# A change to a kernel

A Trainium2 kernel in raw Bass. Each change is traced through the code before it is run; then its result is given, and at the end why.

## The inputs

From the reference program:

~~~python
D_MODEL = 2048
BATCH = 1
SEQ = 512
DEPTH = 1
DEC_BATCH = 8
DEC_SEQ = 1
PAST_LEN = 4096
PAGE_SIZE = 128
GLA_HEADS = 4
GLA_KEY_W = D_MODEL // 2
GLA_VAL_W = D_MODEL
GLA_DK = GLA_KEY_W // GLA_HEADS
GLA_DV = GLA_VAL_W // GLA_HEADS
GLA_RANK = 16
GLA_GATE_NORM = 16.0
GLA_CHUNK = 64
GMLP_W = D_MODEL // 2
GMLP_GROUPS = 4
GMLP_DG = GMLP_W // GMLP_GROUPS
GMLP_CHUNK = 128
N_MEM = 256
XA_HEADS = 4
XA_W = D_MODEL // 2
XA_DH = XA_W // XA_HEADS
N_BRANCH = 3
PEER_HEADS = 8
PEER_KEY_DIM = 256
PEER_HALF = PEER_KEY_DIM // 2
N_KEYS = 128
N_EXPERTS = N_KEYS * N_KEYS
PEER_TOPK = 16
PEER_BLOCK = 128
EPS = 1e-6
IN_SIZES = (GLA_KEY_W, GLA_KEY_W, GLA_VAL_W, GLA_VAL_W, GLA_RANK, GMLP_W, GMLP_W, XA_W, N_BRANCH * D_MODEL)
IN_COLS = GLA_KEY_W * 2 + GLA_VAL_W * 2 + GLA_RANK + GMLP_W * 2 + XA_W + N_BRANCH * D_MODEL
kernel_name = "hybrid_gla_gmlp_peer_decode_step"
~~~

The reference program's inputs, by name, type and shape:

~~~text
x_prompt: float32 [1, 512, 2048]
x_sample: float32 [8, 1, 2048]
mem_prompt: float32 [1, 256, 2048]
state_gla: float32 [1, 8, 4, 256, 512]
cache_mem_k: float32 [1, 8, 256, 4, 256]
cache_mem_v: float32 [1, 8, 256, 4, 256]
norm_mix_g: float32 [1, 2048]
w_in: float32 [1, 2048, 15376]
b_gate: float32 [1, 6144]
w_alpha_up: float32 [1, 16, 1024]
b_alpha: float32 [1, 1024]
gla_norm_g: float32 [1, 2048]
gmlp_ln_g: float32 [1, 1024]
gmlp_ln_b: float32 [1, 1024]
gmlp_w_s: float32 [1, 4, 128, 128]
gmlp_b_s: float32 [1, 4, 128]
mem_norm_g: float32 [1, 2048]
w_mem_kv: float32 [1, 2048, 2048]
w_br_gla: float32 [1, 2048, 2048]
w_br_gmlp: float32 [1, 1024, 2048]
w_br_xattn: float32 [1, 1024, 2048]
w_out: float32 [1, 2048, 2048]
norm_ffn_g: float32 [1, 2048]
peer_w_q: float32 [1, 2048, 2048]
peer_sub_k1: float32 [1, 8, 128, 128]
peer_sub_k2: float32 [1, 8, 128, 128]
peer_u: float32 [1, 16384, 2048]
peer_v: float32 [1, 16384, 2048]
norm_final_g: float32 [2048]
~~~

## The kernel

This version passes the check below. Parts that the changes do not touch are left out, as marked.

~~~python
from contextlib import ExitStack
from dataclasses import dataclass
import numpy as np
import concourse.bass as bass
from concourse import mybir
from concourse.alu_op_type import AluOpType as ALU
ACT = mybir.ActivationFunctionType
AX = mybir.AxisListType
F32 = mybir.dt.float32
F32R = mybir.dt.float32r
U32 = mybir.dt.uint32
P = 128
D = 2048
KT = D // P
TP = 512
TS = 8
TN = TP + TS
MEM = 256
EPS = 1e-6
HEADS = 4
DK = 256
DV = 512
RANK = 16
CH = 128
NCH = TP // CH
SUB = 32
GATE_NORM = 16.0
CLAMP = float(np.exp(40.0))
# ... lines 29 to 41 left out
GP = 2 * CH
WA = GP + TS
WB = GP
HALF = WA // 2
WZ = WA + WB
N_MEM0 = 0
N_XQ = 16
N_Q = N_XQ + 8
N_K = N_Q + 8
N_V = N_K + 8
N_LOW = N_V + 16
N_GU = N_LOW + 1
N_GV = N_GU + 8
N_R = N_GV + 8
N_G = N_R + 16
N_BA = N_G + 48
N_BC = N_BA + 16
N_BB = N_BC + 8
N_OUT = N_BB + 8
N_WQ = N_OUT + 16
N_END = N_WQ + 16
N_U0 = N_R + 12
N_UNITS = N_U0 + 4 * TS
N_UEND = N_END + NU
C_MIX, C_FFN, C_MEM, C_BG, C_BA, C_GLA = 0, 16, 32, 48, 96, 104
NCOLS = 120
SBUF0 = 16512
# ... lines 69 to 77 stand in the diff
    b: int
    w: int
    units: int
# ... lines 81 to 85 left out
    def samples(self):
        return self.b == 0
GA = Group(0, WA, 3, 0, 0, 0, 0)
GB = Group(1, WB, 2, 3, 2, HEADS, WA)
def unit(u):
    return (CH, slice(u * CH, (u + 1) * CH)) if u < 2 else (TS, slice(GP, WA))
def mixer_kernel(nc, ins, outs):
    ctx = ExitStack()
    with ctx:
        def sb(name, shape, dt, at):
            return nc.alloc_sbuf_tensor_at("sb_" + name, shape, dt, offset=SBUF0 + at)
        def sem(name):
            return ctx.enter_context(nc.semaphore(name))
        def dram(name, shape):
            return nc.dram_tensor("dram_" + name, shape, F32).ap()
        ident = sb("ident", [P, P], F32, 0)
        ones = sb("ones", [P, P], F32, 512)
        tri = sb("tri", [P, P], F32, 1024)
        pcols = sb("pcols", [P, NCOLS], F32, 1536)
# ... lines 105 to 114 left out
        R_RAW = 9344
        raw = sb("raw", [P, 3, D], F32, R_RAW)
        R_M = R_RAW + 3 * 8192
        R_SM = R_M + 97792
        R_P = R_SM + 3808
# ... lines 120 to 131 left out
        bra = sb("bra", [P, KT, WA], F32, R_M)
        state = sb("state", [P, 8, DV], F32, R_M + 16896)
        bcum = sb("bcum", [P, 8, GP], F32, R_M + 33280)
        gx = bcum
        gy = sb("gy", [P, 8, GP], F32, R_M + 41472)
        qe = sb("qe", [P, 8, CH], F32, R_M + 41472)
        kd = sb("kd", [P, 8, CH], F32, R_M + 45568)
        eb = sb("eb", [P, 8, CH], F32, R_M + 49664)
        ki = sb("ki", [P, 2, 8, CH], F32, R_M + 53760)
        kdtok = sb("kdtok", [P, 1024], F32, R_M + 61952)
        w_up = sb("w_up", [RANK, 1024], F32, R_M + 61952)
        scores_t = sb("scores_t", [P, HEADS, CH], F32, R_M + 66048)
# ... lines 144 to 147 left out
        vtok = sb("vtok", [P, D], F32, R_M + 86528)
        norm_a = sb("norm_a", [P, HEADS, CH], F32, R_M + 94720)
        low = sb("low", [RANK, GP], F32, R_M + 94720)
        keep = sb("keep", [P, GP], F32, R_M + 96768)
# ... lines 152 to 161 left out
        os_ = sb("os_", [P, KT, TS], F32, R_SM + 1280)
        sqs = sb("sqs", [P, KT, TS], F32, R_SM + 1792)
        norm_s = sb("norm_s", [P, HEADS, TS], F32, R_SM + 2304)
# ... lines 165 to 169 left out
        qk = sb("qk", [P, HEADS, TS], F32, R_P + 67072)
# ... lines 171 to 175 left out
        rs = bra[:, :, GP:WA]
# ... lines 177 to 201 left out
        x1 = sb("x1", [P, KT, WA], F32, R_M)
        h2 = sb("h2", [P, KT, WA], F32, R_M + 16896)
        stage = [sb("stage0", [P, D], F32, R_M + 33792), sb("stage1", [P, D], F32, R_M + 41984)]
# ... lines 205 to 211 stand in the diff
        sc = [sb("sc0", [P, PH, 2, NK], F32, R_P + 57344), sb("sc1", [P, PH, 2, NK], F32, R_P + 49152),
              sb("sc_s", [P, PH, 2, NK], F32, R_P + 49152),
              sb("sc2", [P, PH, 2, NK], F32, R_M + 75264), sb("sc3", [P, PH, 2, NK], F32, R_RAW + 16384)]
        R_S = R_P + 65536
# ... lines 216 to 225 left out
        sums = sb("sums", [P, 16], F32, R_S + 4928)
# ... lines 227 to 254 left out
        squares = sb("squares", [P, D], F32, R_RAW + 8192)
        htok2 = sb("htok2", [TS, D], F32, R_RAW)
        psum = ctx.enter_context(nc.psum_tensor("psum", [P, 8, 512], F32))
# ... lines 258 to 261 left out
        state_dram = dram("state", [P, 8, DV])
# ... lines 263 to 276 left out
        out_ready = sem("out_ready")
        evac_done = sem("evac_done")
        z_stored = [sem(f"z_stored{i}") for i in range(4)]
        squares_ready = sem("squares_ready")
        SQUARES_GLA, SQUARES_Y = 6, 11
        sums_ready = sem("sums_ready")
        spread_ready = sem("spread_ready")
        root_in = sem("root_in")
        root_out = sem("root_out")
        ROOTS_GLA, ROOTS_SP, ROOTS_X1, ROOTS_Y = (3, 7), (6, 12), (9, 14), 15
        normed = sem("normed")
# ... lines 288 to 317 left out
        low_loaded = sem("low_loaded")
        up_ready = sem("up_ready")
        up_read = sem("up_read")
        gx_ready = sem("gx_ready")
        gy_ready = sem("gy_ready")
        bcum_ready = sem("bcum_ready")
        chunk_loaded = sem("chunk_loaded")
        eb_ready = sem("eb_ready")
        qe_ready = sem("qe_ready")
        kd_in = sem("kd_in")
        kd_exp = sem("kd_exp")
        kd_ready = sem("kd_ready")
        sub_in = sem("sub_in")
        sub_exp = sem("sub_exp")
        sub_ready = sem("sub_ready")
        sub_scored = sem("sub_scored")
        sc_ready = sem("sc_ready")
        rows_turned = sem("rows_turned")
        rows_tok = sem("rows_tok")
        kd_turned = sem("kd_turned")
        kd_tok = sem("kd_tok")
        o_ready = sem("o_ready")
        o_summed = sem("o_summed")
        o_normed = sem("o_normed")
        o_read = sem("o_read")
        kv_ready = sem("kv_ready")
        kv_read = sem("kv_read")
        state_done = sem("state_done")
        state_stored = sem("state_stored")
        vc_loaded = sem("vc_loaded")
        rc_loaded = sem("rc_loaded")
        st_in = [sem(f"st_in{i}") for i in range(2)]
        st_out = [sem(f"st_out{i}") for i in range(2)]
# ... lines 351 to 356 left out
        os_ready = sem("os_ready")
# ... lines 358 to 363 left out
        stage_stored = [sem("stage_stored0"), sem("stage_stored1")]
# ... lines 365 to 423 left out
        def products(pe, slot, acts, kts, w0, bank, ntok, ready=None):
# ... lines 425 to 443 left out
        def place_b(n):
            return BLOCKS_B.index(n)
        def raw_use_b(k):
            return RAW_A[k % 3] + k // 3 + 1
        def load_b(sp, k):
            if k >= len(BLOCKS_B):
                return
            if k < 3:
# ... lines 452 to 465 stand in the diff
            last.then_inc(out_ready, 1)
        PLAIN = [(N_MEM0, N_XQ, ACT.Copy, MEM), (N_XQ, N_LOW, ACT.Copy, WA), (N_LOW, N_GU, ACT.Copy, WA),
                 (N_GU, N_GV, ACT.Gelu, WA), (N_GV, N_R, ACT.Gelu, WA), (N_R, N_R + 4, ACT.Silu, WZ), (N_R + 4, N_R + 8, ACT.Silu, WZ), (N_R + 8, N_U0, ACT.Silu, WZ),
                 (N_U0, N_G, ACT.Silu, WZ),
# ... lines 470 to 511 left out
        def row_of(rows, s, half=0):
# ... lines 513 to 908 left out
        def pe_project(pe):
            for n0, n1, func, ntok in PLAIN:
# ... lines 911 to 946 left out
                    seg_loop(pe, n0 + ATT_MAX, n1, body)
                    continue
# ... lines 949 to 977 stand in the diff
            return range(g.c0, g.c0 + 2)
# ... lines 979 to 991 stand in the diff
            for c in chunks(g)[:-1]:
                sp.wait_ge(kd_ready, c + 1)
                sp.wait_ge(sub_ready, 4 * c + 4)
                sp.wait_ge(qe_ready, c + 2)
                load_chunk(sp, c + 1, ((qc, N_Q, 8), (kc, N_K, 8)), chunk_loaded)
# ... lines 997 to 1004 stand in the diff
                sp.dma_start(dst[:], z[n:n + k, :, t0:t0 + CH].rearrange("n p t -> p n t")).then_inc(loaded, 16)
        def rc_of(c):
            return bra[:, :, cols(c)]
        def pool_gla(pool):
            for k in range(2):
                pool.wait_ge(st_out[k], 16 * TS * HEADS // 2)
            pool.wait_ge(st_read, TS * HEADS)
            pool.wait_ge(evac_done, N_BA)
# ... lines 1013 to 1015 left out
            nc.gpsimd.memset(keep[:].rearrange("p (c t) -> p c t", t=CH)[:, :, 0:1], 0.0).then_inc(pool_made, 1)
            pool.wait_ge(bcum_ready, 1)
            for c in chunks(GA):
                b = bcum[:, :, cols(c)]
                if c > 0:
                    pool.wait_ge(kd_turned, c)
# ... lines 1022 to 1042 stand in the diff
                    pe.wait_ge(sub_ready, 4 * c + i + 1)
                    if i == 0 and c > 0:
                        pe.wait_ge(sc_ready, c)
# ... lines 1046 to 1066 left out
                for h in range(HEADS):
                    for j in range(4):
                        at = psum[:, h, j * P:(j + 1) * P]
# ... lines 1070 to 1076 left out
                for f in range(8):
                    if f >= 2:
                        pe.wait_ge(kv_read, 8 * c + f - 1)
                    nc.tensor.matmul(psum[:, 5 + f % 2, :], kdtok[:, f * P:(f + 1) * P],
                                     vtok[:, (f // 2) * DV:(f // 2 + 1) * DV], start=True, stop=True).then_inc(kv_ready, 1)
                pe.wait_ge(squares_ready, SQUARES_GLA + c + 2)
                pe.wait_ge(root_in, ROOTS_GLA[g.b] + c + 1)
                for h in range(HEADS):
                    for j in range(4):
                        last = nc.tensor.matmul(psum[:, 7, h * CH:(h + 1) * CH], ones[:], vc[:, 4 * h + j, :],
# ... lines 1087 to 1097 stand in the diff
                nc.scalar.activation(gy[:, 4 * k:4 * k + 4], gy[:, 4 * k:4 * k + 4], ACT.Exp, scale=-1.0)
# ... lines 1099 to 1108 stand in the diff
                nc.scalar.activation(ki[:, i % 2, :, 0:rows_of(i)], ki[:, i % 2, :, 0:rows_of(i)], ACT.Exp,
                                     scale=1.0 / GATE_NORM).then_inc(sub_exp, 1)
            def exps_ahead(c):
                sub_exps(c, 0)
                sub_exps(c, 1)
                act.wait_ge(kd_in, c + 1)
                nc.scalar.activation(kd[:], kd[:], ACT.Exp, scale=1.0 / GATE_NORM).then_inc(kd_exp, 1)
            exps_ahead(g.c0)
            for c in chunks(g):
# ... lines 1118 to 1125 left out
                act.wait_ge(rows_turned, c + 5)
                if c > 0:
                    act.wait_ge(kv_ready, 8 * c)
                nc.scalar.activation(vtok[:].rearrange("p (b f) -> p b f", b=4), psum[:, 0:4, :], ACT.Copy).then_inc(rows_tok, 1)
                if c + 1 < g.c0 + 2:
                    exps_ahead(c + 1)
                act.wait_ge(o_ready, c + 1)
                nc.scalar.activation(vc[:].rearrange("p (h j) t -> p h (j t)", h=4), psum[:, 0:4, :],
# ... lines 1134 to 1158 stand in the diff
                dve.drain()
# ... lines 1160 to 1187 stand in the diff
                if 4 * c + i >= 2:
                    dve.wait_ge(sub_scored, 4 * c + i - 1)
                nc.vector.tensor_tensor(qi[:, i % 2], bcum[:, :, t0 + i * SUB:t0 + (i + 1) * SUB],
                                        mid.to_broadcast([P, 8, SUB]), ALU.subtract)
                nc.vector.tensor_tensor(ki[:, i % 2, :, 0:rows], mid.to_broadcast([P, 8, rows]),
                                        bcum[:, :, t0:t0 + rows], ALU.subtract)
                dve.drain().then_inc(sub_in, 1)
            def sub_products(c, i):
                rows = rows_of(i)
                dve.wait_ge(sub_exp, 4 * c + i + 1)
                nc.vector.scalar_tensor_tensor(out=qi[:, i % 2], in0=qi[:, i % 2], scalar=CLAMP,
                                               in1=qc[:, :, i * SUB:(i + 1) * SUB], op0=ALU.min, op1=ALU.mult)
                nc.vector.scalar_tensor_tensor(out=ki[:, i % 2, :, 0:rows], in0=ki[:, i % 2, :, 0:rows], scalar=CLAMP,
                                               in1=kc[:, :, 0:rows], op0=ALU.min, op1=ALU.mult)
                dve.drain().then_inc(sub_ready, 1)
            def products_ahead(c):
                dve.wait_ge(chunk_loaded, 32 * (c + 1))
                sub_products(c, 0)
                sub_products(c, 1)
                dve.wait_ge(kd_exp, c + 1)
# ... lines 1208 to 1216 stand in the diff
                if c > 0:
                    dve.wait_ge(o_ready, c)
                nc.vector.scalar_tensor_tensor(out=qe[:], in0=qc[:], scalar=DK ** -0.5, in1=eb[:], op0=ALU.mult,
# ... lines 1220 to 1229 stand in the diff
                    sl = slice(i * SUB, (i + 1) * SUB)
                    nc.vector.tensor_tensor(scores_t[0:rows, :, sl],
                                            psum[0:rows, 4, :].rearrange("p (h t) -> p h t", h=HEADS)[:, :, sl],
                                            tri[0:rows, sl].unsqueeze(1).to_broadcast([rows, HEADS, SUB]), ALU.mult)
                dve.drain().then_inc(sc_ready, 1)
# ... lines 1235 to 1243 stand in the diff
                    nc.vector.scalar_tensor_tensor(out=state[:, f, :], in0=state[:, f, :], scalar=eb[:, f, CH - 1:CH],
                                                   in1=psum[:, 5 + f % 2, :], op0=ALU.mult, op1=ALU.add).then_inc(kv_read, 1)
# ... lines 1246 to 1256 stand in the diff
                v4 = vc[:].rearrange("p (h j) t -> p h j t", h=HEADS)
                nc.vector.tensor_tensor(v4, psum[:, 0:4, :].rearrange("p h (j t) -> p h j t", j=4),
# ... lines 1259 to 1264 stand in the diff
            if g.samples:
                sp.dma_start(kvt[:], z[0:16, :, 0:MEM].rearrange("n p t -> p n t")).then_inc(kvt_loaded, 16)
            else:
                sp.dma_start(kvt[:, 0:8, :], z[0:8, :, 0:MEM].rearrange("n p t -> p n t")).then_inc(kvt_loaded, 16)
                sp.dma_start(vmem[:], outs["mem_v"].rearrange("(m p) f -> p m f", p=P)).then_inc(kvt_loaded, 16)
# ... lines 1270 to 1277 left out
        def pe_attention(pe, g):
            h0 = g.h0
            def scores(h):
                if h >= 2:
                    pe.wait_ge(att_exp, h0 + h)
                for tt in range(2):
                    for dt in range(2):
                        last = nc.tensor.matmul(psum[:, 2 * (h % 2), tt * MEM:(tt + 1) * MEM],
                                                xq[:, 2 * h + dt, tt * P:(tt + 1) * P], kvt[:, 2 * h + dt, :],
                                                start=(dt == 0), stop=(dt == 1))
                last.then_inc(att_scores, 1)
# ... lines 1289 to 1360 left out
        def dve_attention(dve, g, beside=lambda k: None):
# ... lines 1362 to 1414 left out
        def sp_merge(sp, n0, n1, gates=(True, True)):
# ... lines 1416 to 1548 left out
        def dve_spatial(dve, g, beside=lambda k: None):
# ... lines 1550 to 1852 left out
        N_ROWS = V_S + TS + 1
# ... lines 1854 to 2410 left out
        def _(sp):
# ... lines 2412 to 2421 left out
            sp_merge(sp, N_BB, N_OUT - 2)
            sp_merge(sp, N_OUT - 2, N_OUT, gates=(False, True))
# ... lines 2424 to 2430 stand in the diff
            sp_merge_b(sp, N_BA, N_BC)
            sp_spatial(sp, GB)
# ... lines 2433 to 2436 left out
            sp.wait_ge(state_stored, 32)
# ... lines 2438 to 2442 left out
        def _(act):
# ... lines 2444 to 2446 left out
            act.wait_ge(o_normed, 3)
# ... lines 2448 to 2450 left out
            act_merge(act, N_BC, N_BB)
            act_spatial(act, GA)
# ... lines 2453 to 2459 stand in the diff
            act_attention(act, GB)
            act_spatial(act, GB)
# ... lines 2462 to 2465 left out
        def _(dve):
# ... lines 2467 to 2478 left out
            gone = [0]
            def beside(k, limit=N_ROWS):
# ... lines 2481 to 2488 stand in the diff
            dve_spatial(dve, GB, beside)
            dve_merge_b(dve, N_BB, N_OUT, beside, (2, 1))
# ... lines 2491 to 2497 left out
        def _(pe):
# ... lines 2499 to 2501 left out
            pe_merge(pe, N_BA, N_BC, of_a, range(KT), ready=lambda kt: wait_piece(pe, kt, 9))
# ... lines 2503 to 2507 left out
            pe.wait_ge(br_hi, BR_A)
            pe.wait_ge(br_lo, BR_A)
# ... lines 2510 to 2516 stand in the diff
            pe.wait_ge(br_hi, BR_A + HEADS)
            pe_merge_b(pe, N_BC, N_BB, brb)
            pe_spatial(pe, GB)
# ... lines 2520 to 2530 left out
def lay_out(inputs):
# ... lines 2532 to 2543 left out
    q, k, v, r, low, gu, gv, xq, g = [w[:, cuts[i]:cuts[i + 1]] for i in range(9)]
    low = np.concatenate([low, np.zeros((D, P - RANK), w.dtype)], 1)
# ... lines 2546 to 2551 left out
    cols = np.concatenate([a("norm_mix_g")[0], a("norm_ffn_g")[0], a("mem_norm_g")[0],
# ... lines 2553 to 2574 left out
_OUTS = [("y_prompt", (TP, D)), ("y_sample", (TS, D)), ("gla_p", (HEADS, DK, DV)), ("gla_s", (TS, HEADS, DK, DV)),
# ... lines 2576 to 2581 left out
    ins = {k[3:]: nc.dram_tensor(k, v.shape, mybir.dt.from_np(v.dtype), kind="ExternalInput").ap() for k, v in arrays.items()}
    outs = {k: nc.dram_tensor(f"out_{k}", shape, F32, kind="ExternalOutput").ap() for k, shape in _OUTS}
# ... lines 2584 to 2590 left out
~~~

## The check

Each version is built for the chip and then run in the instruction-level simulator with its race detector on. The run must end, and the outputs must be finite and agree with the reference within bounds. A version can fail by a data race, a semaphore race, a deadlock, NaN or inf, wrong values, a read of memory that it has not written, or a refusal by the build. The simulator fills memory that was never written with NaN and refuses most reads of bytes that still belong to an earlier tile.

## Change 1, to the kernel above

~~~diff
--- before.py
+++ after.py
@@ -69,9 +69,12 @@
 def outputs_before(n):
     return n + max(0, min(n, N_OUT) - N_BC)
 OUTS_A = outputs_before(N_END)
-BLOCKS_B = tuple(range(N_XQ, N_R)) + tuple(range(N_BA, N_END))
+PROJECTIONS_B = (N_LOW,) + tuple(range(N_Q, N_LOW)) + tuple(range(N_GU, N_R)) + tuple(range(N_XQ, N_Q))
+BLOCKS_B = PROJECTIONS_B + tuple(range(N_BA, N_END))
 def out_b(n):
-    return OUTS_A + (n - N_XQ if n <= N_R else N_R - N_XQ + outputs_before(n) - N_BA)
+    return OUTS_A + (PROJECTIONS_B.index(n) if n < N_R else N_R - N_XQ + outputs_before(n) - N_BA)
+def done_b(n):
+    return out_b(n) + 1 if n < N_R else out_b(n + 1)
 OUTS_U = out_b(N_END)
 @dataclass(frozen=True)
 class Group:
@@ -205,7 +208,18 @@
         pq = sb("pq", [P, KT, WA], F32, R_M + 50176)
         keys = sb("keys", [P, PH, 2, NK], F32, R_M + 67072)
         sq2 = sb("sq2", [P, WA], F32, R_SM)
-        hxb2 = sb("hxb2", [P, KT, WB], F32, R_M + 75264)
+        hxb2 = sb("hxb2", [P, KT, WB], F32, R_M + 80384)
+        ki_b = sb("ki_b", [P, 8, CH], F32, R_M + 53760)
+        w_up_b = sb("w_up_b", [RANK, 1024], F32, R_M + 57856)
+        kc_b = sb("kc_b", [P, 8, CH], F32, R_M + 57856)
+        kdtok_b = sb("kdtok_b", [P, 1024], F32, R_M + 57856)
+        scores_b = sb("scores_b", [P, HEADS, CH], F32, R_M + 61952)
+        qi_b = sb("qi_b", [P, 2, 8, SUB], F32, R_M + 64000)
+        qc_b = sb("qc_b", [P, 8, CH], F32, R_M + 66048)
+        vc_b = sb("vc_b", [P, KT, CH], F32, R_M + 70144)
+        vtok_b = sb("vtok_b", [P, D], F32, R_M + 70144)
+        norm_b = sb("norm_b", [P, HEADS, CH], F32, R_M + 78336)
+        low_b = sb("low_b", [RANK, GP], F32, R_M + 78336)
         ring = [sb(f"ring{i}", [P, D], F32, R_P + 8192 * i) for i in range(RING)]
         htok = sb("htok", [P, D], F32, R_P + 49152)
         acc = sb("acc", [P, D], F32, R_P + 57344)
@@ -452,14 +466,14 @@
                 sp.wait_ge(hi_ready, N_END)
                 sp.wait_ge(lo_ready, N_END)
             else:
-                sp.wait_ge(out_ready, out_b(BLOCKS_B[k - 3] + 1))
+                sp.wait_ge(out_ready, done_b(BLOCKS_B[k - 3]))
             sp.dma_start(raw[:, k % 3, :], ins["wstream"][BLOCKS_B[k]]).then_inc(raw_landed[k % 3], 16)
         def bank_b(q):
-            return psum[:, q % 4, 0:WB]
+            return psum[:, 6 + q % 2 if q < out_b(N_BA) else q % 4, 0:WB]
         def products_b(pe, n, q, acts, kts, w0):
             k = place_b(n)
             pe.wait_ge(raw_landed[k % 3], 16 * raw_use_b(k))
-            pe.wait_ge(evac_done, q - 3)
+            pe.wait_ge(evac_done, q - (1 if q < out_b(N_BA) else 3))
             for i, kt in enumerate(kts):
                 last = nc.tensor.matmul(bank_b(q), raw[:, k % 3, w0 + i * P:w0 + (i + 1) * P], acts[:, kt, 0:WB],
                                         start=(i == 0), stop=(i == len(kts) - 1))
@@ -949,29 +963,14 @@
                 seg_loop(pe, n0, n1, body)
         Z_A = ((N_BA + 1) // 2, N_BA // 2, 0, 0)
         def z_slot(n):
-            return (n - N_XQ) % 4
+            return place_b(n) % 4
         Z_B = tuple(Z_A[k] + len(range(k, N_R - N_XQ, 4)) for k in range(4))
         def z_buffer(n):
             return (zst, gt)[z_slot(n) // 2][:, z_slot(n) % 2, 0:WB]
         def z_use_b(n):
-            return Z_A[z_slot(n)] + (n - N_XQ) // 4 + 1
+            return Z_A[z_slot(n)] + place_b(n) // 4 + 1
         def func_of(n):
             return [func for n0, n1, func, _ in PLAIN if n0 <= n < n1][0]
-        def sp_project_b(sp):
-            for n in range(N_XQ, N_R):
-                load_b(sp, place_b(n) + 3)
-                sp.wait_ge(evac_done, out_b(n + 1))
-                sp.dma_start(z[n, :, WA:WZ], z_buffer(n)).then_inc(z_stored[z_slot(n)], 16)
-        def act_project_b(act):
-            for n in range(N_XQ, N_R):
-                act.wait_ge(out_ready, out_b(n + 1))
-                if z_use_b(n) > 1:
-                    act.wait_ge(z_stored[z_slot(n)], 16 * (z_use_b(n) - 1))
-                nc.scalar.activation(z_buffer(n), bank_b(out_b(n)), func_of(n)).then_inc(evac_done, 1)
-        def pe_project_b(pe):
-            pe.wait_ge(normed, 14)
-            for n in range(N_XQ, N_R):
-                products_b(pe, n, out_b(n), hxb2, range(KT), 0)
         def rows_of(i):
             return (32, 64, 128, 128)[i]
         def chunks(g):
@@ -979,13 +978,10 @@
         def cols(c):
             return slice(c % 2 * CH, (c % 2 + 1) * CH)
         def sp_gla(sp, g):
-            for k in range(4 if g.b else 2):
-                sp.wait_ge(z_stored[k], 16 * (Z_B if g.b else Z_A)[k])
+            for k in range(2):
+                sp.wait_ge(z_stored[k], 16 * Z_A[k])
             sp.wait_ge(cache_used, 2 * TS)
             sp.dma_start(low[:], z[N_LOW, 0:RANK, g.z0:g.z0 + GP]).then_inc(low_loaded, 16)
-            if g.b:
-                sp.dma_start(w_up[:], ins["w_up"]).then_inc(low_loaded, 16)
-                sp.dma_start(state[:], state_dram[:]).then_inc(rc_loaded, 16)
             load_chunk(sp, g.c0, ((qc, N_Q, 8), (kc, N_K, 8)), chunk_loaded)
             sp.dma_start(bra[:, :, 0:g.w], z[N_R:N_G, :, g.z0:g.z0 + g.w].rearrange("n p t -> p n t")).then_inc(rc_loaded, 16)
             load_chunk(sp, g.c0, ((vc, N_V, 16),), vc_loaded)
@@ -997,8 +993,7 @@
                 sp.wait_ge(o_normed, c + 2)
                 load_chunk(sp, c + 1, ((vc, N_V, 16),), vc_loaded)
             sp.wait_ge(state_done, g.c0 + 2)
-            dst = outs["gla_p"].rearrange("h (k p) v -> p (h k) v", p=P) if g.b else state_dram[:]
-            sp.dma_start(dst, state[:]).then_inc(state_stored, 16)
+            sp.dma_start(state_dram[:], state[:]).then_inc(state_stored, 16)
         def load_chunk(sp, c, what, loaded):
             t0 = c // 2 * WA + cols(c).start
             for dst, n, k in what:
@@ -1022,21 +1017,18 @@
                 nc.gpsimd.tensor_tensor(kd[:], b[:, :, CH - 1:CH].to_broadcast([P, 8, CH]), b,
                                         ALU.subtract).then_inc(kd_in, 1)
         def pe_gla(pe, g):
-            pe.wait_ge(evac_done, out_b(N_BA) if g.b else N_BA)
-            pe.wait_ge(low_loaded, 80 if g.b else 48)
+            pe.wait_ge(evac_done, N_BA)
+            pe.wait_ge(low_loaded, 48)
             for f in range(8):
                 nc.tensor.matmul(psum[:, f, 0:GP], w_up[:, f * P:(f + 1) * P], low[:], start=True,
                                  stop=True).then_inc(up_ready, 1)
-            pe.wait_ge(up_read, 8 * g.b + 8)
-            if g.samples:
-                pe.wait_ge(squares_ready, SQUARES_GLA + 1)
-                for h in range(HEADS):
-                    for j in range(4):
-                        last = nc.tensor.matmul(psum[:, 7, h * TS:(h + 1) * TS], ones[:], sqs[:, 4 * h + j, :],
-                                                start=(j == 0), stop=(j == 3))
-                last.then_inc(o_summed, 1)
-            else:
-                pe.wait_ge(rc_loaded, 48)
+            pe.wait_ge(up_read, 8)
+            pe.wait_ge(squares_ready, SQUARES_GLA + 1)
+            for h in range(HEADS):
+                for j in range(4):
+                    last = nc.tensor.matmul(psum[:, 7, h * TS:(h + 1) * TS], ones[:], sqs[:, 4 * h + j, :],
+                                            start=(j == 0), stop=(j == 3))
+            last.then_inc(o_summed, 1)
             for c in chunks(g):
                 for i in range(4):
                     rows = rows_of(i)
@@ -1087,11 +1079,10 @@
                                                 start=(j == 0), stop=(j == 3))
                 last.then_inc(o_summed, 1)
         def act_gla(act, g):
-            if g.samples:
-                act.wait_ge(os_ready, 1)
-                nc.scalar.activation(sqs[:], os_[:], ACT.Square).then_inc(squares_ready, 1)
+            act.wait_ge(os_ready, 1)
+            nc.scalar.activation(sqs[:], os_[:], ACT.Square).then_inc(squares_ready, 1)
             for k in range(2):
-                act.wait_ge(gx_ready, 2 * g.b + 3 + k)
+                act.wait_ge(gx_ready, 3 + k)
                 nc.scalar.activation(gy[:, 4 * k:4 * k + 4], gx[:, 4 * k:4 * k + 4], ACT.Abs)
             act.drain()
             for k in range(2):
@@ -1099,10 +1090,9 @@
             act.drain()
             for k in range(2):
                 nc.scalar.activation(gy[:, 4 * k:4 * k + 4], gy[:, 4 * k:4 * k + 4], ACT.Ln, bias=1.0).then_inc(gy_ready, 1)
-            if g.samples:
-                act.wait_ge(root_in, ROOTS_GLA[0] + 1)
-                nc.scalar.activation(norm_s[:], norm_s[:], ACT.Sqrt).then_inc(root_out, 1)
-            act.wait_ge(bcum_ready, g.b + 1)
+            act.wait_ge(root_in, ROOTS_GLA[0] + 1)
+            nc.scalar.activation(norm_s[:], norm_s[:], ACT.Sqrt).then_inc(root_out, 1)
+            act.wait_ge(bcum_ready, 1)
             def sub_exps(c, i):
                 act.wait_ge(sub_in, 4 * c + i + 1)
                 nc.scalar.activation(qi[:, i % 2], qi[:, i % 2], ACT.Exp, scale=1.0 / GATE_NORM)
@@ -1134,25 +1124,23 @@
                                      ACT.Square).then_inc(squares_ready, 1)
                 act.wait_ge(root_in, ROOTS_GLA[g.b] + c + 2)
                 nc.scalar.activation(norm_a[:], norm_a[:], ACT.Sqrt).then_inc(root_out, 1)
-        def dve_gla(dve, g, beside=lambda k: None):
-            if g.samples:
-                for k in range(2):
-                    dve.wait_ge(st_out[k], 16 * TS * HEADS // 2)
+        def dve_gla(dve, g):
+            for k in range(2):
+                dve.wait_ge(st_out[k], 16 * TS * HEADS // 2)
             for f in range(8):
-                dve.wait_ge(up_ready, 8 * g.b + f + 2)
+                dve.wait_ge(up_ready, f + 2)
                 nc.vector.tensor_scalar(gx[:, f, :], psum[:, f, 0:GP], pcols[:, C_BA + f:C_BA + f + 1], None,
                                         ALU.add).then_inc(up_read, 1)
                 if f % 4 == 3:
                     dve.drain().then_inc(gx_ready, 1)
-            beside(3)
-            dve.wait_ge(rc_loaded, 48 if g.b else 16)
+            dve.wait_ge(rc_loaded, 16)
             for kt in range(KT):
                 last = nc.vector.tensor_scalar(bra[:, kt, 0:g.w], bra[:, kt, 0:g.w], pcols[:, C_GLA + kt:C_GLA + kt + 1], None,
                                                ALU.mult)
             dve.drain()
             dve.wait_ge(pool_made, 2)
             for k in range(2):
-                dve.wait_ge(gy_ready, 2 * g.b + 2 + k)
+                dve.wait_ge(gy_ready, 2 + k)
                 q = slice(4 * k, 4 * k + 4)
                 nc.vector.scalar_tensor_tensor(out=gx[:, q], in0=gx[:, q], scalar=0.0, in1=gy[:, q], op0=ALU.min,
                                                op1=ALU.subtract)
@@ -1160,28 +1148,19 @@
                 for f in range(4 * k, 4 * k + 4):
                     nc.vector.tensor_tensor_scan(bcum[:, f, :], keep[:], gx[:, f, :], 0.0, ALU.mult, ALU.add)
             dve.drain().then_inc(bcum_ready, 1)
-            if g.samples:
-                dve.wait_ge(o_summed, 1)
-                nc.vector.tensor_scalar(norm_s[:], psum[:, 7, 0:HEADS * TS].rearrange("p (h t) -> p h t", h=HEADS), 1.0 / DV, EPS,
-                                        ALU.mult, ALU.add).then_inc(root_in, 1)
-                dve.wait_ge(root_out, ROOTS_GLA[0] + 1)
-                nc.vector.reciprocal(norm_s[:], norm_s[:])
-                dve.drain()
-                nc.vector.tensor_tensor(sqs[:].rearrange("p (h j) s -> p h j s", h=HEADS),
-                                        os_[:].rearrange("p (h j) s -> p h j s", h=HEADS),
-                                        norm_s[:].unsqueeze(2).to_broadcast([P, HEADS, 4, TS]), ALU.mult)
-                dve.drain()
-                nc.vector.tensor_tensor(rs, rs, sqs[:], ALU.mult).then_inc(o_normed, 1)
-                nc.vector.memset(scores_t[:], 0.0)
-                dve.drain()
-            else:
-                nc.vector.memset(scores_t[:], 0.0)
-                dve.drain()
-            def kd_exponents(c):
-                b = bcum[:, :, cols(c)]
-                dve.wait_ge(kd_turned, c)
-                nc.vector.tensor_tensor(kd[:], b[:, :, CH - 1:CH].to_broadcast([P, 8, CH]), b,
-                                        ALU.subtract).then_inc(kd_in, 1)
+            dve.wait_ge(o_summed, 1)
+            nc.vector.tensor_scalar(norm_s[:], psum[:, 7, 0:HEADS * TS].rearrange("p (h t) -> p h t", h=HEADS), 1.0 / DV, EPS,
+                                    ALU.mult, ALU.add).then_inc(root_in, 1)
+            dve.wait_ge(root_out, ROOTS_GLA[0] + 1)
+            nc.vector.reciprocal(norm_s[:], norm_s[:])
+            dve.drain()
+            nc.vector.tensor_tensor(sqs[:].rearrange("p (h j) s -> p h j s", h=HEADS),
+                                    os_[:].rearrange("p (h j) s -> p h j s", h=HEADS),
+                                    norm_s[:].unsqueeze(2).to_broadcast([P, HEADS, 4, TS]), ALU.mult)
+            dve.drain()
+            nc.vector.tensor_tensor(rs, rs, sqs[:], ALU.mult).then_inc(o_normed, 1)
+            nc.vector.memset(scores_t[:], 0.0)
+            dve.drain()
             def sub_exponents(c, i):
                 rows, t0 = rows_of(i), cols(c).start
                 mid = bcum[:, :, t0 + i * SUB + SUB // 2 - 1:t0 + i * SUB + SUB // 2]
@@ -1208,9 +1187,6 @@
                 nc.vector.tensor_tensor(kd[:], kd[:], kc[:], ALU.mult).then_inc(kd_ready, 1)
             sub_exponents(g.c0, 0)
             sub_exponents(g.c0, 1)
-            if g.b:
-                kd_exponents(g.c0)
-            beside(3)
             products_ahead(g.c0)
             for c in chunks(g):
                 dve.wait_ge(eb_ready, c + 1)
@@ -1220,10 +1196,8 @@
                                                op1=ALU.mult).then_inc(qe_ready, 1)
                 sub_exponents(c, 2)
                 sub_exponents(c, 3)
-                beside(3)
                 sub_products(c, 2)
                 sub_products(c, 3)
-                beside(1)
                 dve.wait_ge(sub_scored, 4 * c + 4)
                 for i in range(4):
                     rows = rows_of(i)
@@ -1235,9 +1209,6 @@
                 if c + 1 < g.c0 + 2:
                     sub_exponents(c + 1, 0)
                     sub_exponents(c + 1, 1)
-                    if g.b:
-                        kd_exponents(c + 1)
-                beside(3)
                 dve.wait_ge(o_ready, c + 1)
                 for f in range(8):
                     dve.wait_ge(kv_ready, 8 * c + f + 1)
@@ -1246,11 +1217,9 @@
                 dve.drain().then_inc(state_done, 1)
                 if c + 1 < g.c0 + 2:
                     products_ahead(c + 1)
-                beside(1)
                 dve.wait_ge(o_summed, c + 2)
                 nc.vector.tensor_scalar(norm_a[:], psum[:, 7, :].rearrange("p (h t) -> p h t", h=HEADS), 1.0 / DV, EPS,
                                         ALU.mult, ALU.add).then_inc(root_in, 1)
-                beside(1)
                 dve.wait_ge(root_out, ROOTS_GLA[g.b] + c + 2)
                 nc.vector.reciprocal(norm_a[:], norm_a[:])
                 dve.drain()
@@ -1259,6 +1228,297 @@
                                         norm_a[:].unsqueeze(2).to_broadcast([P, HEADS, 4, CH]), ALU.mult).then_inc(o_read, 1)
                 dve.drain()
                 nc.vector.tensor_tensor(rc_of(c), rc_of(c), vc[:], ALU.mult).then_inc(o_normed, 1)
+        PE_AT = {3: ("up",), 20: ("sub0", 2), 23: ("sub2", 2), 26: ("sub3", 2), 28: ("kd", 2), 35: ("v", 2), 36: ("o", 2),
+                 37: ("kv", 2), 39: ("sub0", 3), 40: ("sums", 2), 43: ("sub2", 3), 45: ("sub3", 3), 47: ("kd_v", 3), 48: ("o", 3),
+                 49: ("kv", 3), 51: ("sums", 3)}
+        ACT_AT = {5: ("gate",), 10: ("ahead_eb", 2), 21: ("sub2", 2), 24: ("sub3", 2), 29: ("kdtok", 2), 32: ("ahead", 3),
+                  35: ("vtok", 2), 38: ("squares_eb", 2), 41: ("root", 2), 42: ("sub2", 3), 44: ("sub3", 3), 47: ("kdtok_vtok", 3),
+                  50: ("squares", 3), 52: ("root", 3)}
+        SP_AT = {1: ("low",), 4: ("r",), 18: ("qk", 2), 30: ("q", 3), 34: ("v", 2), 38: ("k", 3), 43: ("v", 3), 53: ("state",)}
+        def stored_b(sp, n):
+            for k in range(4):
+                sp.wait_ge(z_stored[k], 16 * (Z_A[k] + len(range(k, n, 4))))
+        def sp_step_b(sp, step, c=2):
+            if step == "low":
+                sp.wait_ge(stage_stored[0], 64)
+                sp.wait_ge(stage_stored[1], 48)
+                stored_b(sp, 1)
+                sp.dma_start(low_b[:], z[N_LOW, 0:RANK, WA:WZ]).then_inc(low_loaded, 16)
+                sp.dma_start(w_up_b[:], ins["w_up"]).then_inc(low_loaded, 16)
+                sp.dma_start(state[:], state_dram[:]).then_inc(rc_loaded, 16)
+            if step == "r":
+                sp.dma_start(bra[:, :, 0:WB], z[N_R:N_G, :, WA:WZ].rearrange("n p t -> p n t")).then_inc(rc_loaded, 16)
+            if step == "qk":
+                stored_b(sp, 17)
+                sp.wait_ge(up_ready, 17)
+                load_chunk(sp, c, ((qc_b, N_Q, 8), (kc_b, N_K, 8)), chunk_loaded)
+            if step == "q":
+                sp.wait_ge(sub_ready, 4 * c)
+                sp.wait_ge(qe_ready, c + 1)
+                load_chunk(sp, c, ((qc_b, N_Q, 8),), chunk_loaded)
+            if step == "k":
+                sp.wait_ge(kv_ready, 8 * c)
+                load_chunk(sp, c, ((kc_b, N_K, 8),), chunk_loaded)
+            if step == "v":
+                if c == 2:
+                    stored_b(sp, 33)
+                else:
+                    sp.wait_ge(o_normed, c + 1)
+                load_chunk(sp, c, ((vc_b, N_V, 16),), vc_loaded)
+            if step == "state":
+                sp.wait_ge(state_done, 4)
+                sp.dma_start(outs["gla_p"].rearrange("h (k p) v -> p (h k) v", p=P), state[:]).then_inc(state_stored, 16)
+        def sp_project_b(sp):
+            for k, n in enumerate(PROJECTIONS_B):
+                load_b(sp, k + 3)
+                sp.wait_ge(evac_done, out_b(n) + 1)
+                sp.dma_start(z[n, :, WA:WZ], z_buffer(n)).then_inc(z_stored[z_slot(n)], 16)
+                if k in SP_AT:
+                    sp_step_b(sp, *SP_AT[k])
+        def ki_of(i):
+            return ki_b[:, :, (0, 32, 0, 0)[i]:(32, 96, 128, 128)[i]]
+        def pe_step_b(pe, step, c=2):
+            def sub(i):
+                rows = rows_of(i)
+                pe.wait_ge(sub_ready, 4 * c + i + 1)
+                if i == 0:
+                    pe.wait_ge(sc_ready, c)
+                    if c > 2:
+                        pe.wait_ge(kv_read, 8 * c)
+                for h in range(HEADS):
+                    for dt in range(2):
+                        last = nc.tensor.matmul(psum[0:rows, 4, h * CH + i * SUB:h * CH + (i + 1) * SUB],
+                                                ki_of(i)[:, 2 * h + dt, :], qi_b[:, i % 2, 2 * h + dt, :],
+                                                start=(dt == 0), stop=(dt == 1))
+                last.then_inc(sub_scored, 1)
+            if step == "up":
+                pe.wait_ge(low_loaded, 80)
+                for f in range(8):
+                    nc.tensor.matmul(psum[:, f // 2, f % 2 * GP:(f % 2 + 1) * GP], w_up_b[:, f * P:(f + 1) * P], low_b[:],
+                                     start=True, stop=True).then_inc(up_ready, 1)
+            if step == "sub0":
+                sub(0)
+                sub(1)
+            if step == "sub2":
+                sub(2)
+            if step == "sub3":
+                sub(3)
+            if step in ("kd", "kd_v"):
+                pe.wait_ge(kd_ready, c + 1)
+                pe.wait_ge(sc_ready, c + 1)
+                if c > 2:
+                    pe.wait_ge(root_in, ROOTS_GLA[1] + c + 1)
+                for f in range(8):
+                    last = nc.tensor.transpose(psum[:, 4 + f // 4, (f % 4) * P:(f % 4 + 1) * P], kd[:, f, :], ident[:])
+                last.then_inc(kd_turned, 1)
+            if step in ("v", "kd_v"):
+                pe.wait_ge(vc_loaded, 16 * (c + 1))
+                pe.wait_ge(up_read, 16)
+                pe.wait_ge(o_read, c)
+                for f in range(KT):
+                    last = nc.tensor.transpose(psum[:, f // 4, (f % 4) * P:(f % 4 + 1) * P], vc_b[:, f, :], ident[:])
+                last.then_inc(rows_turned, 1)
+            if step == "o":
+                pe.wait_ge(rc_loaded, 48)
+                pe.wait_ge(state_done, c)
+                pe.wait_ge(qe_ready, c + 2)
+                pe.wait_ge(rows_tok, c + 4)
+                for h in range(HEADS):
+                    for j in range(4):
+                        at = psum[:, h, j * P:(j + 1) * P]
+                        nc.tensor.matmul(at, vtok_b[:, h * DV + j * P:h * DV + (j + 1) * P], scores_b[:, h, :],
+                                         start=True, stop=False)
+                        for dt in range(2):
+                            last = nc.tensor.matmul(at, state[:, 2 * h + dt, j * P:(j + 1) * P],
+                                                    qe[:, 2 * h + dt, :], start=False, stop=(dt == 1))
+                last.then_inc(o_ready, 1)
+            if step == "kv":
+                pe.wait_ge(kd_tok, c + 1)
+                for f in range(8):
+                    if f >= 2:
+                        pe.wait_ge(kv_read, 8 * c + f - 1)
+                    nc.tensor.matmul(psum[:, 4 + f % 2, :], kdtok_b[:, f * P:(f + 1) * P],
+                                     vtok_b[:, (f // 2) * DV:(f // 2 + 1) * DV], start=True, stop=True).then_inc(kv_ready, 1)
+            if step == "sums":
+                pe.wait_ge(squares_ready, SQUARES_GLA + c + 2)
+                pe.wait_ge(kv_read, 8 * c + 8)
+                for h in range(HEADS):
+                    for j in range(4):
+                        last = nc.tensor.matmul(psum[:, 5, h * CH:(h + 1) * CH], ones[:], vc_b[:, 4 * h + j, :],
+                                                start=(j == 0), stop=(j == 3))
+                last.then_inc(o_summed, 1)
+        def pe_project_b(pe):
+            pe.wait_ge(normed, 14)
+            for k, n in enumerate(PROJECTIONS_B):
+                products_b(pe, n, out_b(n), hxb2, range(KT), 0)
+                if k in PE_AT:
+                    pe_step_b(pe, *PE_AT[k])
+        def act_step_b(act, step, c=2):
+            def sub_exps(i):
+                act.wait_ge(sub_in, 4 * c + i + 1)
+                nc.scalar.activation(qi_b[:, i % 2], qi_b[:, i % 2], ACT.Exp, scale=1.0 / GATE_NORM)
+                nc.scalar.activation(ki_of(i), ki_of(i), ACT.Exp, scale=1.0 / GATE_NORM).then_inc(sub_exp, 1)
+            if step == "gate":
+                for k in range(2):
+                    act.wait_ge(gx_ready, 5 + k)
+                    nc.scalar.activation(gy[:, 4 * k:4 * k + 4], gx[:, 4 * k:4 * k + 4], ACT.Abs)
+                act.drain()
+                for k in range(2):
+                    nc.scalar.activation(gy[:, 4 * k:4 * k + 4], gy[:, 4 * k:4 * k + 4], ACT.Exp, scale=-1.0)
+                act.drain()
+                for k in range(2):
+                    nc.scalar.activation(gy[:, 4 * k:4 * k + 4], gy[:, 4 * k:4 * k + 4], ACT.Ln, bias=1.0).then_inc(gy_ready, 1)
+            if step in ("ahead", "ahead_eb"):
+                sub_exps(0)
+                sub_exps(1)
+                act.wait_ge(kd_in, c + 1)
+                nc.scalar.activation(kd[:], kd[:], ACT.Exp, scale=1.0 / GATE_NORM).then_inc(kd_exp, 1)
+            if step == "sub2":
+                sub_exps(2)
+            if step == "sub3":
+                sub_exps(3)
+            if step in ("kdtok", "kdtok_vtok"):
+                act.wait_ge(kd_turned, c + 1)
+                act.wait_ge(sub_ready, 4 * c + 4)
+                nc.scalar.activation(kdtok_b[:].rearrange("p (b f) -> p b f", b=2), psum[:, 4:6, :], ACT.Copy).then_inc(kd_tok, 1)
+            if step in ("vtok", "kdtok_vtok"):
+                act.wait_ge(rows_turned, c + 5)
+                nc.scalar.activation(vtok_b[:].rearrange("p (b f) -> p b f", b=4), psum[:, 0:4, :], ACT.Copy).then_inc(rows_tok, 1)
+            if step in ("squares", "squares_eb"):
+                act.wait_ge(o_ready, c + 1)
+                act.wait_ge(kv_ready, 8 * c + 8)
+                nc.scalar.activation(vc_b[:].rearrange("p (h j) t -> p h (j t)", h=4), psum[:, 0:4, :],
+                                     ACT.Square).then_inc(squares_ready, 1)
+            if step == "root":
+                act.wait_ge(root_in, ROOTS_GLA[1] + c + 2)
+                nc.scalar.activation(norm_b[:], norm_b[:], ACT.Sqrt).then_inc(root_out, 1)
+            if step in ("ahead_eb", "squares_eb"):
+                e = c + (step == "squares_eb")
+                if e > 2:
+                    act.wait_ge(qe_ready, e + 1)
+                    act.wait_ge(state_done, e)
+                nc.scalar.activation(eb[:], bcum[:, :, cols(e)], ACT.Exp, scale=1.0 / GATE_NORM).then_inc(eb_ready, 1)
+        def act_project_b(act):
+            for k, n in enumerate(PROJECTIONS_B):
+                act.wait_ge(out_ready, out_b(n) + 1)
+                if z_use_b(n) > 1:
+                    act.wait_ge(z_stored[z_slot(n)], 16 * (z_use_b(n) - 1))
+                nc.scalar.activation(z_buffer(n), bank_b(out_b(n)), func_of(n)).then_inc(evac_done, 1)
+                if k in ACT_AT:
+                    act_step_b(act, *ACT_AT[k])
+        def dve_project_b(dve, beside):
+            def sub_exponents(c, i):
+                rows, t0 = rows_of(i), cols(c).start
+                mid = bcum[:, :, t0 + i * SUB + SUB // 2 - 1:t0 + i * SUB + SUB // 2]
+                dve.wait_ge(sub_scored, 4 * c + (0, 0, 2, 3)[i])
+                nc.vector.tensor_tensor(qi_b[:, i % 2], bcum[:, :, t0 + i * SUB:t0 + (i + 1) * SUB],
+                                        mid.to_broadcast([P, 8, SUB]), ALU.subtract)
+                nc.vector.tensor_tensor(ki_of(i), mid.to_broadcast([P, 8, rows]), bcum[:, :, t0:t0 + rows], ALU.subtract)
+                dve.drain().then_inc(sub_in, 1)
+            def kd_exponents(c):
+                b = bcum[:, :, cols(c)]
+                dve.wait_ge(kd_turned, c)
+                nc.vector.tensor_tensor(kd[:], b[:, :, CH - 1:CH].to_broadcast([P, 8, CH]), b,
+                                        ALU.subtract).then_inc(kd_in, 1)
+            def sub_products(c, i):
+                rows = rows_of(i)
+                dve.wait_ge(sub_exp, 4 * c + i + 1)
+                nc.vector.scalar_tensor_tensor(out=qi_b[:, i % 2], in0=qi_b[:, i % 2], scalar=CLAMP,
+                                               in1=qc_b[:, :, i * SUB:(i + 1) * SUB], op0=ALU.min, op1=ALU.mult)
+                nc.vector.scalar_tensor_tensor(out=ki_of(i), in0=ki_of(i), scalar=CLAMP,
+                                               in1=kc_b[:, :, 0:rows], op0=ALU.min, op1=ALU.mult)
+                dve.drain().then_inc(sub_ready, 1)
+            def products_ahead(c):
+                dve.wait_ge(chunk_loaded, 32 * (c + 1))
+                sub_products(c, 0)
+                sub_products(c, 1)
+                dve.wait_ge(kd_exp, c + 1)
+                nc.vector.tensor_tensor(kd[:], kd[:], kc_b[:], ALU.mult).then_inc(kd_ready, 1)
+                dve.wait_ge(eb_ready, c + 1)
+                dve.wait_ge(o_ready, c)
+                nc.vector.scalar_tensor_tensor(out=qe[:], in0=qc_b[:], scalar=DK ** -0.5, in1=eb[:], op0=ALU.mult,
+                                               op1=ALU.mult).then_inc(qe_ready, 1)
+            def scores(c, rows):
+                sub_exponents(c, 2)
+                beside(rows[0])
+                sub_products(c, 2)
+                beside(rows[1])
+                sub_exponents(c, 3)
+                beside(rows[2])
+                sub_products(c, 3)
+                beside(rows[3])
+                dve.wait_ge(sub_scored, 4 * c + 4)
+                for i in range(4):
+                    n = rows_of(i)
+                    sl = slice(i * SUB, (i + 1) * SUB)
+                    nc.vector.tensor_tensor(scores_b[0:n, :, sl],
+                                            psum[0:n, 4, :].rearrange("p (h t) -> p h t", h=HEADS)[:, :, sl],
+                                            tri[0:n, sl].unsqueeze(1).to_broadcast([n, HEADS, SUB]), ALU.mult)
+                dve.drain().then_inc(sc_ready, 1)
+            def new_state(c):
+                dve.wait_ge(o_ready, c + 1)
+                for f in range(8):
+                    dve.wait_ge(kv_ready, 8 * c + f + 1)
+                    nc.vector.scalar_tensor_tensor(out=state[:, f, :], in0=state[:, f, :], scalar=eb[:, f, CH - 1:CH],
+                                                   in1=psum[:, 4 + f % 2, :], op0=ALU.mult, op1=ALU.add).then_inc(kv_read, 1)
+                dve.drain().then_inc(state_done, 1)
+            def normed_out(c):
+                dve.wait_ge(o_summed, c + 2)
+                nc.vector.tensor_scalar(norm_b[:], psum[:, 5, :].rearrange("p (h t) -> p h t", h=HEADS), 1.0 / DV, EPS,
+                                        ALU.mult, ALU.add).then_inc(root_in, 1)
+                beside(2)
+                dve.wait_ge(root_out, ROOTS_GLA[1] + c + 2)
+                nc.vector.reciprocal(norm_b[:], norm_b[:])
+                dve.drain()
+                v4 = vc_b[:].rearrange("p (h j) t -> p h j t", h=HEADS)
+                nc.vector.tensor_tensor(v4, psum[:, 0:4, :].rearrange("p h (j t) -> p h j t", j=4),
+                                        norm_b[:].unsqueeze(2).to_broadcast([P, HEADS, 4, CH]), ALU.mult).then_inc(o_read, 1)
+                dve.drain()
+                nc.vector.tensor_tensor(rc_of(c), rc_of(c), vc_b[:], ALU.mult).then_inc(o_normed, 1)
+            beside(7)
+            for f in range(8):
+                dve.wait_ge(up_ready, f + 10)
+                nc.vector.tensor_scalar(gx[:, f, :], psum[:, f // 2, f % 2 * GP:(f % 2 + 1) * GP], pcols[:, C_BA + f:C_BA + f + 1],
+                                        None, ALU.add).then_inc(up_read, 1)
+                if f % 4 == 3:
+                    dve.drain().then_inc(gx_ready, 1)
+            beside(3)
+            dve.wait_ge(rc_loaded, 48)
+            for kt in range(KT):
+                nc.vector.tensor_scalar(bra[:, kt, 0:WB], bra[:, kt, 0:WB], pcols[:, C_GLA + kt:C_GLA + kt + 1], None, ALU.mult)
+            for k in range(2):
+                dve.wait_ge(gy_ready, 4 + k)
+                q = slice(4 * k, 4 * k + 4)
+                nc.vector.scalar_tensor_tensor(out=gx[:, q], in0=gx[:, q], scalar=0.0, in1=gy[:, q], op0=ALU.min,
+                                               op1=ALU.subtract)
+                dve.drain()
+                for f in range(4 * k, 4 * k + 4):
+                    nc.vector.tensor_tensor_scan(bcum[:, f, :], keep[:], gx[:, f, :], 0.0, ALU.mult, ALU.add)
+            nc.vector.memset(scores_b[:], 0.0)
+            dve.drain().then_inc(bcum_ready, 1)
+            sub_exponents(2, 0)
+            sub_exponents(2, 1)
+            kd_exponents(2)
+            beside(28)
+            products_ahead(2)
+            beside(6)
+            scores(2, (3, 4, 3, 4))
+            beside(6)
+            sub_exponents(3, 0)
+            sub_exponents(3, 1)
+            kd_exponents(3)
+            beside(16)
+            new_state(2)
+            beside(2)
+            products_ahead(3)
+            beside(3)
+            normed_out(2)
+            scores(3, (2, 2, 2, 2))
+            beside(6)
+            new_state(3)
+            beside(4)
+            normed_out(3)
+            beside(16)
         def sp_attention_first(sp, g):
             sp.wait_ge(o_normed, 3 + 2 * g.b)
             sp.dma_start(xq[:], z[N_XQ:N_Q, :, g.z0:g.z0 + GP].rearrange("n p t -> p n t")).then_inc(xq_loaded, 16)
@@ -2424,7 +2684,7 @@
             sp_vn_out(sp)
             sp_out(sp)
             sp_project_b(sp)
-            sp_gla(sp, GB)
+            stored_b(sp, N_R - N_XQ)
             sp_attention_first(sp, GB)
             load_gate_b(sp, 0)
             load_gate_b(sp, 1)
@@ -2453,7 +2713,6 @@
             act_merge(act, N_BB, N_OUT)
             act_out(act)
             act_project_b(act)
-            act_gla(act, GB)
             act_soft(act, 0)
             act_gelu(act, 0)
             act_gelu(act, 1)
@@ -2481,8 +2740,7 @@
                 for _ in range(min(k, limit - gone[0])):
                     gone[0] += 1
                     next(rows, None)
-            beside(95)
-            dve_gla(dve, GB, beside)
+            dve_project_b(dve, beside)
             dve_merge_b(dve, N_BA, N_BC, beside, (2,))
             dve_attention(dve, GB, beside)
             dve_merge_b(dve, N_BC, N_BB, beside, (2, 1))
@@ -2510,7 +2768,6 @@
             pe_merge(pe, N_BB, N_OUT, of_br2, range(8))
             pe_out(pe)
             pe_project_b(pe)
-            pe_gla(pe, GB)
             pe.wait_ge(o_normed, 5)
             pe_merge_b(pe, N_BA, N_BC, bra)
             pe_attention(pe, GB)
~~~

### Trace

1. Hunks in order.
- `PROJECTIONS_B`, `out_b`, `done_b`: new order of group B's projection blocks.
- Buffers: `hxb2` moves to R_M+80384; `ki_b` through `low_b` are added at R_M+53760..80384.
- `load_b`, `bank_b`, `products_b`: `raw` reuse, banks 6/7, `evac_done` q-1.
- `z_slot`, `z_use_b`: staging slots by place. The old project functions go.
- `sp_gla`, `pe_gla`, `act_gla`, `dve_gla`: B branches, their waits and the `beside` calls go.
- New tables `PE_AT`, `ACT_AT`, `SP_AT`, with step functions and `dve_project_b`: GLA of chunks 2 and 3 between projections, banks 0-5.
- Engine programs: separate GLA calls for `GB` go; `stored_b(sp, 57)` is added.

2. Numbering. N_XQ=16, N_Q=24, N_K=32, N_V=40, N_LOW=56, N_GU=57, N_R=73, N_BA=137. Places: low 0, q 1-8, k 9-16, v 17-32, gu/gv 33-48, xq 49-56, so 57 = N_R - N_XQ. OUTS_A = 201+16 = 217. `out_b` gives 217..273, and `out_b(N_BA)` = 274. `done_b` gives 218 for the first block. No gap.

3. Projection banks. q=217 uses bank 7 and q=218 bank 6. q=219 returns to bank 7 and waits `evac_done` 218, which includes q=217's evacuation. The last, q=273, waits 272 and follows q=271. At q=274, bank 2 is used after `pe.wait_ge(o_normed, 5)`, by which DVE has finished banks 0-3. The rotation closes. The last users of banks 6 and 7 in group A are in left-out lines.

4. Can a merge evacuation on DVE meet an `evac_done` wait meant for ACT's q=273? SP runs `stored_b(sp, N_R - N_XQ)` before `load_gate_b`, and those stores follow all ACT evacuations. The wait in `dve_merge_b` on the gate is left out, so this rests there without a finding.

5. Z staging. `stored_b(1)` adds one use to slot 0; `stored_b(17)` covers low, q, k; `stored_b(33)` covers v; 57 gives 15,14,14,14, equal to `Z_B`. ACT waits for the slot's previous store before rewriting, so the counts are exact.

6. Layout. `ki_b` 53760-57856, `w_up_b`/`kc_b`/`kdtok_b` to 61952, `scores_b` to 64000, `qi_b` to 66048, `qc_b` to 70144, `vc_b`/`vtok_b` to 78336, `norm_b`/`low_b` to 80384, `hxb2` to 96768, where `keep` begins. Nothing printed collides. These bytes cover `pq` and `keys`. SP reaches "low" after `evac_done` 219, so PE is past its earlier matmuls (the Trainium skill's TensorE page: matmuls complete in program order). `stage_stored` 64 and 48 guard the stages.

7. Aliases. `kc_b` replaces `w_up_b` after `up_ready` 17. `kdtok_b` replaces `kc_b` after `kd_turned` c+1 and `sub_ready` 4c+4. `kc_b` for chunk 3 waits `kv_ready` 24, after chunk 2's last kv matmul. `vtok_b` replaces `vc_b` after `rows_turned`; the squares replace `vtok_b` after `kv_ready` 8c+8. Chunk 3's v load waits `o_normed` 4, chunk 2's value. All close.

8. `ki_of`: columns 0:32 and 32:96 are disjoint; i=2 and i=3 use 0:128. `sub_exponents` waits 4c+2 before i=2 and 4c+3 before i=3, so both overwritten operands have been read. For c=3, i=0 waits 12. Closed.

9. Progress, chunk 2. PE 20 scores subs 0,1; ACT 21 exponentiates sub 2; PE 23 scores it, ACT 24, PE 26; PE 28 turns kd, ACT 29 copies it. ACT 32 does chunk 3's ahead part after `kd_turned` 3. PE 35, ACT 35, PE 36, PE 37 give v, vtok, o, kv. ACT 38 waits `kv_ready` 24, `qe_ready` 4, `state_done` 3; `new_state(2)` precedes `products_ahead(3)` on DVE. No cycle.

10. Progress, chunk 3. PE 39 waits `sub_ready` 13 and 14, which need SP's k load at 38, ACT 32 and `sub_scored` 12. PE 40 sums, ACT 41 root, then DVE `scores(3)` with ACT 42, PE 43, ACT 44, PE 45. SP 43's v load needs `o_normed` 4, already reachable. PE 47-49, ACT 47 and 50, PE 51, ACT 52 and SP 53 follow. No deadlock.

11. Banks 4 and 5. kd transposes wait `sc_ready` c+1 and, for c=3, `root_in` 11, meaning chunk 2's sums were read from bank 5. kv starts after `kd_tok` and then alternates 4/5 under `kv_read`. sub 0 of chunk 3 waits `kv_read` 24. Sums wait `kv_read` 8c+8. DVE reads the scores only after all four subs. No engine pair shares a bank.

12. The "up" step on banks 0-3. PE writes `psum[:, f // 2, f % 2 * GP:(f % 2 + 1) * GP]` and each matmul has `.then_inc(up_ready, 1)`. f=0 writes bank 0 columns 0:256; f=1 writes bank 0 columns 256:512. No PE wait stands between them. DVE does `dve.wait_ge(up_ready, f + 10)` then reads the same half.

13. Is 10 reached after f=0 or only after f=1? Group A's last wait is f=7 at 9 with eight increments, so one earlier increment exists. SP's `up_ready` 17 equals 1+8+8. The count is therefore 9 on entry, and f=0 makes it 10. DVE may read bank 0, partitions 0-127, while PE writes f=1 into the other half. The pairs (2,3), (4,5) and (6,7) repeat this in banks 1, 2 and 3.

14. Does anything else order them? `beside(7)` gives delay, not order. `up_read` 16 is first awaited at "v", k=35. The removed version used `psum[:, f, 0:GP]`, one bank per f, so it had no such pair. The bytes are disjoint, but the Trainium skill's PSUM page says a TensorE write and a VectorE read in one bank and quadrant collide even at disjoint columns, and asks for guarding by bank.

15. Do the two `start=True` matmuls spoil each other's data? The flag clears bits, not data, and neither group accumulates. Values stay right; only the collision remains.

16. Forecast. Counts, aliases and progress close where printed. The one unguarded pair is the DVE read of `psum[:, f // 2, ...]` at even f against PE's write at f+1 in the same bank. It is unordered on every schedule, though actual overlap in time depends on when DVE arrives after `beside(7)`. Left-out hand-overs from group A are lesser risks. The expected failure is a PSUM bank conflict in the "up" step, with real room for a pass if DVE comes late.

Verdict before the run: it fails with a data race (chance of passing: 42 in 100).

### Result

The version failed with a data race.

~~~text
PsumBankConflict: PSUM bank conflict (core 0): DVE READ(psum) and the earlier PE WRITE(psum) both use PSUM bank 0, partitions 0-31, and nothing orders them: the earlier instruction is PE instruction #13409 and engine DVE is only synchronized with PE instructions through #13408.
Prior Instruction I-14885 :  PE Matmult out=[dt.float32@psum_set+256:[[4096, 128], [1, 256]]] in=[dt.float32@sb_low_b_168_set:[[256, 16], [1, 256]], dt.float32@sb_w_up_b_159_set+128:[[1024, 16], [1, 128]]] start_tensor_calc=True stop_tensor_calc=True tile_size=(32, 128) tile_position=(0, 0)  update:S[up_ready]++1
Current Instruction I-5847 : DVE TensorScalarPtr wait:S[up_ready]>=10 out=[dt.float32@sb_bcum_79_set:[[2048, 128], [1, 256]]] in=[dt.float32@psum_set:[[4096, 128], [1, 256]], dt.float32@sb_pcols_52_set+96:[[120, 128], [1, 1]]] op0=AluOpType.add reverse0=False op1=AluOpType.bypass reverse1=False apply_transpose=False is_tensor_scalar_addr=False is_scalar_tensor_tensor=False is_tensor_tensor_scan=False negate_second_output=False  update:S[up_read]++1
~~~

## Trying a fix

Steps 12 and 13 found this. The DVE read with `up_ready>=10` is f=0 at `psum_set`; PE #13409 at `psum_set+256` is f=1, the bank's other half, and 10 covers only #13408. Each read has to await its bank's odd matmul: counts 11, 13, 15, 17.

~~~diff
--- before.py
+++ after.py
@@ -1478,5 +1478,5 @@
             beside(7)
             for f in range(8):
-                dve.wait_ge(up_ready, f + 10)
+                dve.wait_ge(up_ready, f // 2 * 2 + 11)
                 nc.vector.tensor_scalar(gx[:, f, :], psum[:, f // 2, f % 2 * GP:(f % 2 + 1) * GP], pcols[:, C_BA + f:C_BA + f + 1],
                                         None, ALU.add).then_inc(up_read, 1)
~~~

The waits become 11, 11, 13, 13, 15, 15, 17, 17, so both writes to a bank precede either read. The entry count of 1+8 plus eight increments reaches 17, and PE issues all eight without waiting for DVE, so no deadlock is added. The printed hand-overs of banks 4 and 5 hold. The remaining risk is a fault this early stop hid: left-out lines around `hxb2` and the new buffers, or a count among the interleaved steps. Chance of passing: 77 in 100.

The patched version passed the check.

The run confirms that waits of 11, 13, 15 and 17 remove the conflict, and that no fault hidden behind it failed this check; it was not run on a chip. The patch cures the fault. It gives up only the overlap of DVE's read of a bank's first half with PE's write of the second, and keeps the packing and the interleaving. No other printed place had to be changed to pass this check.

## Why change 1 failed

The deciding rule is in the Trainium skill's PSUM page: guard by bank and quadrant, not by address. Before the change, `dve_gla` also waited for one product at a time, but `psum[:, f, 0:GP]` gave every f its own bank. By that page a TensorE write overlapping a VectorE read there raises `PSUM_COLLISION` on trn2 and mostly corrupts the read. The fault shows on a chip only when the two overlap in time; how often they would was not measured.

The trace in hindsight. Steps 12 to 14 decided it, with the right pair, bank and count.

Step 5's "57 gives 15,14,14,14, equal to `Z_B`" does not hold. Those are only the added uses: `Z_A` is 69, 68, 0, 0, so `Z_B` is 84, 82, 14, 14. The waits still match.

Step 16's "real room for a pass if DVE comes late" leaned on timing, while the message objects that "nothing orders them".

Steps 3, 4 and 16 left group A's last bank users, the `dve_merge_b` gate and the hand-overs to left-out lines. The patched version keeps those places unchanged and passes, which settles them for the simulator only. Step 13's entry count of 9 was inferred; `wait:S[up_ready]>=10` against #13409 confirms it.

To carry over. When a change packs two matmul outputs that had separate PSUM banks into one bank, check that each read by another engine is ordered against both writes wherever they share a bank and quadrant, not just against the write of its own half. The read may wait for the other write, as here, or that write may wait for the read.
